# Regrouping of the dilated-attention and stick-breaking units in the planned step list

A Trainium2 kernel in raw Bass, reviewed for correctness before it was run.

## The reference

~~~python
import jax, jax.numpy as jnp
from jax import lax
import numpy as np
D_MODEL = 1024
BATCH = 1
SEQ = 512
DEPTH = 2
HEAD_DIM = 64
N_HEADS_SB = 4
N_HEADS_FOX = 4
DIL_PATTERNS = ((128, 1), (512, 4), (2048, 16))
N_HEADS_PER_DIL = 4
N_HEADS_DIL = N_HEADS_PER_DIL * len(DIL_PATTERNS)
N_HEADS_MEM = 4
N_MEM = 256
N_BRANCH = 4
Q_BLOCK = 128
ROPE_THETA = 10000.0
EPS = 1e-6
NEG_BIG = -1e4
W_SB = N_HEADS_SB * HEAD_DIM
W_FOX = N_HEADS_FOX * HEAD_DIM
W_DILQKV = N_HEADS_DIL * HEAD_DIM
W_DIL = N_HEADS_PER_DIL * HEAD_DIM
W_MEM = N_HEADS_MEM * HEAD_DIM
IN_SPLITS = (W_SB,) * 4 + (W_FOX,) * 4 + (N_HEADS_FOX,) + (W_DILQKV,) * 3 + (W_DIL, W_MEM, W_MEM, N_BRANCH * D_MODEL)
D_IN = 4 * W_SB + 4 * W_FOX + N_HEADS_FOX + 3 * W_DILQKV + W_DIL + 2 * W_MEM + N_BRANCH * D_MODEL
kernel_name = 'hybrid_sb_fox_dilated_mem_gated'
F32 = jnp.float32
def rms_norm(x, g):
    x32 = x.astype(F32)
    y = x32 * lax.rsqrt(jnp.mean(x32 * x32, axis=-1, keepdims=True) + EPS)
    return (y * g.astype(F32)).astype(x.dtype)
def heads(t, n):
    return t.reshape(t.shape[:-1] + (n, HEAD_DIM))
def rope(x):
    S = x.shape[1]
    half = HEAD_DIM // 2
    inv = ROPE_THETA ** (-jnp.arange(half, dtype=F32) / half)
    ang = jnp.arange(S, dtype=F32)[:, None] * inv[None, :]
    cos = jnp.cos(ang)[None, :, None, :]
    sin = jnp.sin(ang)[None, :, None, :]
    x32 = x.astype(F32)
    x1, x2 = x32[..., :half], x32[..., half:]
    return jnp.concatenate([x1 * cos - x2 * sin, x2 * cos + x1 * sin], axis=-1).astype(x.dtype)
def stick_breaking_attention(q, k, v):
    B, S, H, _ = q.shape
    q = q * HEAD_DIM ** -0.5
    nb = S // Q_BLOCK
    outs = []
    for i in range(nb):
        n = i + 1
        qb = q[:, i * Q_BLOCK:(i + 1) * Q_BLOCK]
        kb, vb = k[:, :n * Q_BLOCK], v[:, :n * Q_BLOCK]
        z = jnp.einsum('bqhd,bkhd->bhqk', qb, kb, preferred_element_type=F32)
        qpos = i * Q_BLOCK + jnp.arange(Q_BLOCK)
        valid = jnp.arange(n * Q_BLOCK)[None, :] < qpos[:, None]
        z = jnp.where(valid, z, NEG_BIG).reshape(B, H, Q_BLOCK, n, Q_BLOCK)
        log_keep = jax.nn.log_sigmoid(-z)
        r_local = lax.cumsum(log_keep, axis=4, reverse=True)
        totals = r_local[..., 0]
        r_later = lax.cumsum(totals, axis=3, reverse=True) - totals
        a = jnp.exp(z + r_local + r_later[..., None]).reshape(B, H, Q_BLOCK, n * Q_BLOCK)
        outs.append(jnp.einsum('bhqk,bkhd->bqhd', a.astype(v.dtype), vb))
    return jnp.concatenate(outs, axis=1)
def forgetting_attention(q, k, v, log_f):
    B, S, H, _ = q.shape
    q = q * HEAD_DIM ** -0.5
    nb = S // Q_BLOCK
    Fk = jnp.transpose(lax.cumsum(log_f, axis=1), (0, 2, 1))[:, :, None, :]
    outs = []
    for i in range(nb):
        n = i + 1
        qb = q[:, i * Q_BLOCK:(i + 1) * Q_BLOCK]
        kb, vb = k[:, :n * Q_BLOCK], v[:, :n * Q_BLOCK]
        s = jnp.einsum('bqhd,bkhd->bhqk', qb, kb, preferred_element_type=F32) - Fk[..., :n * Q_BLOCK]
        qpos = i * Q_BLOCK + jnp.arange(Q_BLOCK)
        valid = jnp.arange(n * Q_BLOCK)[None, :] <= qpos[:, None]
        p = jax.nn.softmax(jnp.where(valid, s, -jnp.inf), axis=-1)
        outs.append(jnp.einsum('bhqk,bkhd->bqhd', p.astype(v.dtype), vb))
    return jnp.concatenate(outs, axis=1)
def dilated_window_attention(q, k, v, window, dilation):
    B, S, H, _ = q.shape
    scale = HEAD_DIM ** -0.5
    n_back = window // dilation
    L = S // dilation
    nb = -(-L // Q_BLOCK)
    Lp = nb * Q_BLOCK
    Bd = B * dilation
    def strided(t):
        t = t.reshape(B, L, dilation, H, HEAD_DIM).transpose(0, 2, 1, 3, 4)
        return t.reshape(Bd, L, H, HEAD_DIM)
    def band(t):
        t = jnp.pad(strided(t), ((0, 0), (Q_BLOCK, Lp - L), (0, 0), (0, 0)))
        t = t.reshape(Bd, nb + 1, Q_BLOCK, H, HEAD_DIM)
        return jnp.concatenate([t[:, :-1], t[:, 1:]], axis=2)
    qs = jnp.pad(strided(q), ((0, 0), (0, Lp - L), (0, 0), (0, 0))).reshape(Bd, nb, Q_BLOCK, H, HEAD_DIM)
    kb, vb = band(k), band(v)
    s = jnp.einsum('bnqhd,bnkhd->bnhqk', qs, kb, preferred_element_type=F32) * scale
    i = jnp.arange(Q_BLOCK)[:, None]
    c = jnp.arange(2 * Q_BLOCK)[None, :]
    dist = i + Q_BLOCK - c
    u_key = (jnp.arange(nb) * Q_BLOCK - Q_BLOCK)[:, None, None] + c[None]
    valid = (dist >= 0) & (dist <= n_back) & (u_key >= 0)
    s = jnp.where(valid[None, :, None], s, -jnp.inf)
    m = jnp.max(s, axis=-1, keepdims=True)
    p = jnp.exp(s - m)
    denom = jnp.sum(p, axis=-1, keepdims=True)
    o = jnp.einsum('bnhqk,bnkhd->bnqhd', (p / denom).astype(v.dtype), vb)
    lse = (m + jnp.log(denom))[..., 0]
    def unstrided(t):
        t = t[:, :L].reshape((B, dilation, L) + t.shape[2:])
        return jnp.swapaxes(t, 1, 2).reshape((B, S) + t.shape[3:])
    o = unstrided(o.reshape(Bd, Lp, H, HEAD_DIM))
    lse = unstrided(jnp.swapaxes(lse, 2, 3).reshape(Bd, Lp, H))
    return o, lse
def dilated_mixture(q, k, v):
    outs, lses = [], []
    for g, (window, dilation) in enumerate(DIL_PATTERNS):
        sl = slice(g * N_HEADS_PER_DIL, (g + 1) * N_HEADS_PER_DIL)
        o, lse = dilated_window_attention(q[:, :, sl], k[:, :, sl], v[:, :, sl], window, dilation)
        outs.append(o)
        lses.append(lse)
    w = jax.nn.softmax(jnp.stack(lses), axis=0)
    o = jnp.sum(w[..., None] * jnp.stack(outs).astype(F32), axis=0)
    return o.astype(q.dtype)
def memory_cross_attention(q, km, vm):
    s = jnp.einsum('bqhd,bmhd->bhqm', q, km, preferred_element_type=F32) * HEAD_DIM ** -0.5
    p = jax.nn.softmax(s, axis=-1)
    return jnp.einsum('bhqm,bmhd->bqhd', p.astype(vm.dtype), vm)
def hybrid_layer(x, mem, ln_g, mem_ln_g, qk_g, w_in, b_forget, w_mem_kv,
                 w_br_sb, w_br_fox, w_br_dil, w_br_mem, w_out):
    B, S, _ = x.shape
    h = rms_norm(x, ln_g)
    u = jnp.einsum('bsd,de->bse', h, w_in)
    split_idx = np.cumsum(IN_SPLITS)[:-1].tolist()
    (q_sb, k_sb, v_sb, z_sb, q_fx, k_fx, v_fx, z_fx, f_fx,
     q_dl, k_dl, v_dl, z_dl, q_mm, z_mm, gate_logits) = jnp.split(u, split_idx, axis=-1)
    o_sb = stick_breaking_attention(heads(q_sb, N_HEADS_SB), heads(k_sb, N_HEADS_SB),
                                    heads(v_sb, N_HEADS_SB)).reshape(B, S, W_SB)
    log_f = jax.nn.log_sigmoid((f_fx + b_forget).astype(F32))
    o_fx = forgetting_attention(rms_norm(heads(q_fx, N_HEADS_FOX), qk_g[0]),
                                rms_norm(heads(k_fx, N_HEADS_FOX), qk_g[1]),
                                heads(v_fx, N_HEADS_FOX), log_f).reshape(B, S, W_FOX)
    o_dl = dilated_mixture(rope(rms_norm(heads(q_dl, N_HEADS_DIL), qk_g[2])),
                           rope(rms_norm(heads(k_dl, N_HEADS_DIL), qk_g[3])),
                           heads(v_dl, N_HEADS_DIL)).reshape(B, S, W_DIL)
    mkv = jnp.einsum('bmd,de->bme', rms_norm(mem, mem_ln_g), w_mem_kv)
    km, vm = jnp.split(mkv, 2, axis=-1)
    o_mm = memory_cross_attention(rms_norm(heads(q_mm, N_HEADS_MEM), qk_g[4]),
                                  rms_norm(heads(km, N_HEADS_MEM), qk_g[5]),
                                  heads(vm, N_HEADS_MEM)).reshape(B, S, W_MEM)
    y_sb = jnp.einsum('bsc,cd->bsd', o_sb * jax.nn.silu(z_sb), w_br_sb)
    y_fx = jnp.einsum('bsc,cd->bsd', o_fx * jax.nn.silu(z_fx), w_br_fox)
    y_dl = jnp.einsum('bsc,cd->bsd', o_dl * jax.nn.silu(z_dl), w_br_dil)
    y_mm = jnp.einsum('bsc,cd->bsd', o_mm * jax.nn.silu(z_mm), w_br_mem)
    g = jax.nn.sigmoid(gate_logits.astype(F32)).astype(x.dtype).reshape(B, S, N_BRANCH, D_MODEL)
    merged = g[:, :, 0] * y_sb + g[:, :, 1] * y_fx + g[:, :, 2] * y_dl + g[:, :, 3] * y_mm
    return x + jnp.einsum('bsd,de->bse', merged, w_out)
def setup_inputs(seed: int = 0) -> dict:
    key = jax.random.key(seed)
    ks = jax.random.split(key, 13)
    def nrm(k, shape, fan_in):
        return jax.random.normal(k, shape, F32) * fan_in ** -0.5
    return {
        'x': jax.random.normal(ks[0], (BATCH, SEQ, D_MODEL), F32),
        'mem': jax.random.normal(ks[1], (BATCH, N_MEM, D_MODEL), F32),
        'ln_gain': 1.0 + 0.02 * jax.random.normal(ks[2], (DEPTH, D_MODEL), F32),
        'mem_ln_gain': 1.0 + 0.02 * jax.random.normal(ks[3], (DEPTH, D_MODEL), F32),
        'qk_gain': 1.0 + 0.02 * jax.random.normal(ks[4], (DEPTH, 6, HEAD_DIM), F32),
        'w_in': nrm(ks[5], (DEPTH, D_MODEL, D_IN), D_MODEL),
        'b_forget': jax.random.uniform(ks[6], (DEPTH, N_HEADS_FOX), F32, 2.0, 6.0),
        'w_mem_kv': nrm(ks[7], (DEPTH, D_MODEL, 2 * W_MEM), D_MODEL),
        'w_br_sb': nrm(ks[8], (DEPTH, W_SB, D_MODEL), W_SB),
        'w_br_fox': nrm(ks[9], (DEPTH, W_FOX, D_MODEL), W_FOX),
        'w_br_dil': nrm(ks[10], (DEPTH, W_DIL, D_MODEL), W_DIL),
        'w_br_mem': nrm(ks[11], (DEPTH, W_MEM, D_MODEL), W_MEM),
        'w_out': nrm(ks[12], (DEPTH, D_MODEL, D_MODEL), D_MODEL),
    }
def reference(x, mem, ln_gain, mem_ln_gain, qk_gain, w_in, b_forget, w_mem_kv,
              w_br_sb, w_br_fox, w_br_dil, w_br_mem, w_out):
    for l in range(DEPTH):
        x = hybrid_layer(x, mem, ln_gain[l], mem_ln_gain[l], qk_gain[l], w_in[l], b_forget[l],
                         w_mem_kv[l], w_br_sb[l], w_br_fox[l], w_br_dil[l], w_br_mem[l], w_out[l])
    return x
_drawn_inputs = setup_inputs
def setup_inputs(seed=0):
    import zlib
    import numpy as np
    out = dict(_drawn_inputs(seed))
    spreads = {}
    factors = {'ln_gain': 5.208, 'mem_ln_gain': 8.0, 'qk_gain': 8.0}
    for name, (base, spread) in spreads.items():
        noise = np.random.default_rng([zlib.crc32(name.encode()), seed]).standard_normal(out[name].shape)
        drawn = base * np.exp(spread * noise) if base else spread * noise
        out[name] = __import__('jax').numpy.asarray(drawn.astype(out[name].dtype))
    for name, factor in factors.items():
        out[name] = (out[name] * factor).astype(out[name].dtype)
    return out
~~~

## The kernel before

This version passed the check below.

Parts that the change does not touch are left out, as marked.

~~~python
from contextlib import ExitStack
import concourse.bass as bass
import numpy as np
from concourse import mybir
P = 128
D = 1024
S = 512
MEM = 256
DEPTH = 2
KT = D // P
HALF = KT // 2
TT = S // P
HD = 64
NH = 4
NG = 3
STRIDE = 4
ROPE_THETA = 10000.0
EPS = 1e-6
NEG = -1e30
EXP_CAP = 1e19
F_LOW = 32
BY_CLASS = 64
RAW_SLOTS = 4
SPLIT_SLOTS = 4
EARLY = SPLIT_SLOTS - 1
P_SLOTS = 3
ROOM_AT_END = 4
ROOM = 5
CONST_LOADS = 3 + 2 * DEPTH
F32 = mybir.dt.float32
F32R = mybir.dt.float32r
ALU = mybir.AluOpType
ACT = mybir.ActivationFunctionType
AX = mybir.AxisListType
DIL, SB, MM, FOX = "dil", "sb", "mem", "fox"
BRANCHES = (DIL, SB, MM, FOX)
W = NH * HD
COLS = {
    SB: dict(q=0, k=W, v=2 * W, z=3 * W),
    FOX: dict(q=4 * W, k=5 * W, v=6 * W, z=7 * W, f=8 * W),
    DIL: dict(q=8 * W + NH, k=11 * W + NH, v=14 * W + NH, z=17 * W + NH),
    MM: dict(q=18 * W + NH, z=19 * W + NH),
}
GATE0 = 20 * W + NH
D_IN = GATE0 + 4 * D
GATE_ORDER = {SB: 0, FOX: 1, DIL: 2, MM: 3}
GAIN = {(FOX, "q"): 0, (FOX, "k"): 1, (DIL, "q"): 2, (DIL, "k"): 3, (MM, "q"): 4, (MM, "k"): 5}
OUT_BANK = (0, 1, 2, 0)
DIL_CHUNKS = 4
BLOCKS = {MM: (((0, 0, 2), (1, 2 * P, 2)), ((2, 0, 2), (3, 2 * P, 2))),
          FOX: (((3, 0, 4),), ((2, 0, 3), (0, 3 * P, 1)), ((1, 0, 2),))}
class Tile:
    def __init__(self, kind, branch, idx):
        self.kind, self.branch, self.idx = kind, branch, idx
        self.items = []
        self.n = 0
        self.width = MEM if kind in ("mk", "mv") else S
    @property
    def normed(self):
        return self.kind == "mk" or (self.kind in "qk" and self.branch != SB)
    @property
    def rope(self):
        return self.kind in "qk" and self.branch == DIL
    @property
    def raw(self):
        return self.kind not in ("g", "y", "o")
    @property
    def of_h(self):
        return self.kind not in ("mk", "mv", "y", "o")
def plan_layer():
    steps, tiles, stream = [], [], []
    def add(kind, *args):
        steps.append((kind, *args))
    def source(t):
        if t.kind in ("mk", "mv"):
            return [("kv", h, (t.idx + 2 * (t.kind == "mv")) * P) for h in range(2)]
        if t.kind == "g":
            return [("in", h, GATE0 + GATE_ORDER[t.branch] * D + t.idx * P) for h in range(2)]
        if t.kind == "y":
            return [(t.branch, 0, t.idx * P)]
        if t.kind == "o":
            return [("out", h, t.idx * P) for h in range(2)]
        return [("in", h, COLS[t.branch][t.kind] + t.idx * P) for h in range(2)]
    def source_tiles(item):
        return 2 if stream[item][0] in BRANCHES else HALF
    def new(kind, branch=None, idx=0):
        t = Tile(kind, branch, idx)
        t.n = len(tiles)
        for s in source(t):
            t.items.append(len(stream))
            stream.append(s)
        tiles.append(t)
        return t
    def row_scores(p):
        return [[("row", DIL, 2 * p + e, c + i) for i in range(2) for e in range(2)] for c in range(0, DIL_CHUNKS, 2)]
    def room():
        return [("room",)]
    def stick_breaking():
        order = [(p, j) for p in range(2) for j in reversed(range(TT))]
        def both(kind, s):
            return [(kind, *order[s], e) for e in range(2)]
        split = []
        for s in range(len(order) + 2):
            if s < len(order):
                yield both("sb_z", s) + both("sb_soft", s)
            if s == 0:
                yield room()
            if s >= 2:
                if s == len(order) + 1:
                    yield from [room()] * 2
                yield both("sb_pv", s - 2) + ([("pair", SB, order[s - 2][0])] if order[s - 2][1] == 0 else [])
                if order[s - 2][1] == 0:
                    split = [("og", SB, order[s - 2][0])]
            if 1 <= s <= len(order):
                yield from ([step] for step in both("sb_sum", s - 1))
            if s < len(order):
                yield both("sb_plus", s)
                yield split + room()
                split = []
                yield from [room()] * (TT - 1 - order[s][1])
        yield split
    def dilated():
        b = DIL
        order = [(p, c) for p in range(2) for c in range(DIL_CHUNKS)]
        later = []
        for s in range(len(order) + 1):
            unit = []
            if s < len(order):
                p, c = order[s]
                unit += [("col", b, 2 * p + e, c) for e in range(2)]
            for e in range(2):
                for _ in range(min(2, len(later)) if e else 0):
                    yield [later.pop(0)]
                if s >= 1:
                    p, c = order[s - 1]
                    h = 2 * p + e
                    unit.append(("pv", b, h, c))
                yield unit
                unit = []
                if s == 0 or c < DIL_CHUNKS - 1:
                    continue
                yield [("fin", b, h)]
                later += [("inv", b, h), ("room",), ("fin2", b, h)]
                if e:
                    later += [("pair", b, p), ("og", b, p)]
        yield from ([step] for step in later)
    def by_rows():
        order = [(b, p, i) for b in (MM, FOX) for p in range(2) for i in range(len(BLOCKS[b]))]
        def both(kind, s):
            return [(kind, *order[s], e) for e in range(2)]
        split = []
        for s in range(len(order) + 1):
            yield (both("rs", s) if s < len(order) else []) + (both("rt", s - 1) if s else [])
            if s < len(order):
                yield both("rd", s)
            if s:
                b, p, i = order[s - 1]
                last = i == len(BLOCKS[b]) - 1
                yield both("rv", s - 1) + split + ([("pair", b, p)] if last else [])
                split = [("og", b, p)] if last else []
        yield split
    waiting = {2: [], 3: [], 4: [], 5: []}
    def dense(group, others=(), lag=1):
        others = list(others)
        weight = sum(map(len, others))
        places = sum(source_tiles(n) for t in group for n in t.items)
        done = given = 0
        order = [(t, h, i) for t in group for h, item in enumerate(t.items) for i in range(source_tiles(item))]
        for t, h, i in order:
            item = t.items[h]
            if i == 0:
                add("split", item + SPLIT_SLOTS - 1)
            add("mm", t, h, i)
            done += 1
            while given * places < weight * done:
                unit = others.pop(0)
                steps.extend(unit)
                given += len(unit)
            if i < source_tiles(item) - 1:
                continue
            if h == 0:
                if waiting[2] and waiting[2][-1].normed:
                    add("low", waiting[2][-1])
                for r in waiting[5]:
                    add("post5", r)
                waiting[5] = []
                while waiting[2] and len(waiting[2]) >= max(lag, 1 + waiting[2][0].normed) and not (waiting[3] and waiting[3][-1].rope and waiting[2][0].rope):
                    waiting[3].append(waiting[2].pop(0))
                    add("post2", waiting[3][-1])
            if h == len(t.items) - 1:
                add("post1", t)
                for r in waiting[3]:
                    add("post3", r)
                for r in waiting[4]:
                    add("post4", r)
                waiting[5] = waiting[4]
                waiting[4] = [r for r in waiting[3] if r.rope]
                waiting[3] = []
                waiting[2].append(t)
    def pair_of(kind, b):
        return [new(kind, b, i) for i in range(2)]
    def named(*names):
        return [new(kind, MM if kind[0] == "m" else DIL, i) for kind, i in names]
    dense(named(("q", 0), ("k", 0), ("q", 2), ("k", 2), ("q", 4), ("k", 4), ("q", 1), ("k", 1)),
          [room(), [("x_sum",)]] + [room()] * 6 + [[("mem_square",)]] + [room()] * 2 + [[("mem_scale",)]] + [room()], lag=2)
    dense(named(("v", 0), ("q", 3), ("k", 3), ("v", 2), ("q", 5), ("k", 5), ("v", 4)),
          [room()] * 2 + [unit for c in range(4) for unit in
                          ([("mem_t", c)] + ([("mem_low", c - 1)] if c else []), room())] + [[("mem_low", 3)], room()], lag=2)
    dense(named(("v", 1), ("mk", 0), ("v", 3), ("mk", 1), ("v", 5), ("z", 0), ("mv", 0), ("z", 1), ("mv", 1)),
          [room()] * 2 + row_scores(0) + [room()] * 6 + row_scores(1) + [room()] * 3 + [[("max", DIL)]] + [room()] * 4, lag=2)
    dense([new(kind, SB, i) for i in range(2) for kind in "qkv"] + [new("f", FOX)] + pair_of("z", SB)
          + pair_of("z", MM) + pair_of("q", MM) + pair_of("k", FOX),
          [*dilated(), *stick_breaking()] + [room()] * ROOM_AT_END)
    dense(pair_of("q", FOX) + pair_of("v", FOX) + pair_of("z", FOX) + [new("g", DIL, dt) for dt in range(KT)],
          [room(), *by_rows()], lag=2)
    for dt in range(KT):
        dense([new("g", SB, dt)] + ([new("y", FOX, dt - 1)] if dt else []))
        dense([new("g", MM, dt), new("y", DIL, dt), new("y", SB, dt)])
        dense([new("g", FOX, dt), new("y", MM, dt)])
    dense([new("y", FOX, KT - 1)])
# ... lines 221 to 227 left out
class Signal:
    now = 0
    def __init__(self, sem, keys):
        self.sem = sem
        self.n = {k: i + 1 for i, k in enumerate(keys)}
        assert len(self.n) == len(keys)
    def of(self, key, ago=0):
        return self.sem, self.n[key] + (Signal.now - ago) * len(self.n)
    def before(self, key):
        n = self.of(key)[1] - 1
        return (self.sem, n) if n else None
class Ring:
# ... lines 240 to 242 left out
    def slot(self, user):
        return (self.at[user] + Signal.now * len(self.users)) % self.n
    def before(self, user):
        i = self.at[user] - self.n
# ... lines 247 to 268 left out
IDENT, ONES, HEADSUM, LATER, EARLIER, M_CAUSAL, M_STRICT, M_BAND, M_COMB_T, M_COMB = range(10)
def build(nc, x_in, mem_in_dram, ln_gain, mem_ln_gain, qk_gain, w_in, b_forget, w_mem_kv, w_br, w_out,
          c_square, c_pick, c_rope, out):
    steps, tiles, stream = plan_layer()
    n_items = len(stream)
    all_items = DEPTH * n_items
    of_kind = lambda kind: [s[1:] for s in steps if s[0] == kind]
    x_dram = nc.dram_tensor("x_scratch", (P, KT * S), F32, kind="Internal").ap()
    ctx = ExitStack()
    with ctx:
        def sb(name, shape, dt=F32):
            return ctx.enter_context(nc.sbuf_tensor(name, shape, dt))
        def bank(name):
            return ctx.enter_context(nc.psum_tensor(name, [P, 512], F32))
        def sem(name):
            return ctx.enter_context(nc.semaphore(name))
# ... lines 285 to 328 left out
        keep_hi, keep_lo = dk_hi, dk_lo
        og = {
            DIL: ([og_dil_hi[:, a, :] for a in range(2)], [og_dil_lo[:, a, :] for a in range(2)]),
            SB: ([dq_hi[:, 2 + a, :] for a in range(2)], [dq_lo[:, 2 + a, :] for a in range(2)]),
# ... lines 333 to 356 left out
        T = bank("turn")
        R = [bank("score0"), bank("score1")]
# ... lines 359 to 419 left out
        qk_hi_ready = signal("qk_hi_ready", [s[1].n for s in steps if (s[0] == "post1" and plain(s[1]))
                                             or (s[0] in ("post3", "post5") and s[1].normed and s[1].rope == (s[0] == "post5"))])
        qk_lo_ready = signal("qk_lo_ready", [s[1].n for s in steps if (s[0] == "post2" and plain(s[1]))
                                             or (s[0] in ("post3", "post5") and s[1].normed and s[1].rope == (s[0] == "post5"))])
        v_turned = signal("v_turned", v_tiles)
        v_ready = signal("v_ready", v_tiles)
# ... lines 426 to 459 left out
        o_ready = signal("o_ready", of_kind("fin2"))
        pair_gated = signal("pair_gated", of_kind("pair"))
        og_hi_ready = signal("og_hi_ready", of_kind("pair"))
        og_lo_ready = signal("og_lo_ready", of_kind("pair"))
        sbk = of_kind("sb_z")
        z_done = signal("z_done", sbk)
# ... lines 466 to 490 left out
        sig_ring = Ring(2, [(t.n, z_ready, t.n) if t.kind == "z" else (t.n, y_gated, tile_at["y", t.branch, t.idx])
                            for t in tiles if t.kind == "z" or (t.kind == "g" and t.branch != DIL)])
        square_ring = Ring(2, [(t.n, normed_ready, t.n) if t.normed else (t.n, f_sum, "softplus")
                               for t in tiles if t.normed or t.kind == "f"])
        normed_users, turned_users = [[], []], [[], []]
        for s in steps:
# ... lines 497 to 513 left out
        out_users = [[], [], []]
        in_other_bank = set([t.n for t in tiles if t.n in head_summed.n or t.n in v_turned.n
                             if t.branch == DIL or t.kind in ("mk", "mv")][1::2])
        for s in steps:
            if s[0] == "x_sum":
# ... lines 519 to 533 left out
            elif s[0] == "sb_z":
                score_users.append((s, z_kept, s[1:]))
            elif s[0] == "sb_sum":
                probs_users.append((s[1:], sb_pv_done, s[1:]))
                if s[2] == TT - 1:
# ... lines 539 to 582 left out
        def square_parts(t):
            i = square_ring.slot(t.n)
            if t.rope or t.kind == "mk":
                return [part[:, i, 0:t.width] for part in (og_dil_hi, og_dil_lo)]
            if t.kind == "q" and t.branch == FOX:
# ... lines 588 to 593 left out
        def halves_there(t):
            i = rope_tiles.index(t.n)
            return halves_in[i % 2], 64 * (Signal.now * len(rope_tiles) // 2 + i // 2 + 1)
        def token_stage(i):
            return (flat(raw[:, :, :]), flat(sig[:, :, :]), mem_tok[:, 0, :], mem_tok[:, 1, :])[i]
# ... lines 599 to 617 left out
        def _(sp):
# ... lines 619 to 652 left out
            for l in range(DEPTH):
                Signal.now = l
                for s in steps:
# ... lines 656 to 663 left out
                    if s[0] != "split":
                        continue
                    g = global_item(s[1])
                    if g + RAW_SLOTS < all_items:
# ... lines 668 to 670 left out
                    if s[1] == EARLY:
                        if l:
                            sp.wait_ge(*pair_gated.of(of_kind("pair")[-1], ago=1))
                        else:
                            sp.wait_ge(x_placed, 2 * TT)
# ... lines 676 to 698 left out
        def _(pe):
            def mm(o, lhsT, rhs, start=False, stop=False):
                return nc.tensor.matmul(o, lhsT, rhs, start=start, stop=stop, skip_group_check=True)
            def three(o, wh, wl, xh, xl, start, stop):
                mm(o, wh, xh, start=start)
                mm(o, wh, xl)
                return mm(o, wl, xh, stop=stop)
            def three_twice(both, start):
                for part in range(3):
                    for o, wh, wl, xh, xl in both:
                        mm(o, wl if part == 2 else wh, xl if part == 1 else xh, start=start and part == 0)
            def out_bank(i):
# ... lines 711 to 727 left out
            for l in range(DEPTH):
                Signal.now = l
                def operand(t, kt):
# ... lines 731 to 734 left out
                    if t.kind == "y":
                        once(og_lo_ready.of((t.branch, kt)))
                        return og[t.branch][0][kt], og[t.branch][1][kt]
                    if t.kind == "o":
                        once(last_m.of("lo") if kt == KT - 1 else m_lo_ready.of(kt))
# ... lines 740 to 761 left out
                for s in steps:
# ... lines 763 to 774 left out
                    elif kind == "out":
                        if l < DEPTH - 1:
                            continue
                        a = min(s[1], 1)
                        for i in range(TT):
                            if s[1] == 1:
# ... lines 781 to 797 left out
                    elif kind == "mm":
                        t, half, i = s[1:]
                        if (l, t.n) == (0, 0):
                            if (half, i) == (0, 0):
                                first_tile()
                            continue
                        g = global_item(t.items[half])
                        o = dense_bank[dense_ring.slot(t.n)][:, 0:t.width]
# ... lines 806 to 812 left out
                        wl = w_lo[:, g % SPLIT_SLOTS, i * P:(i + 1) * P]
                        start, stop = half == 0 and i == 0, half == len(t.items) - 1 and i == parts - 1
                        if t.kind == "f":
                            mm(o, wh, xh, start=start)
# ... lines 817 to 842 left out
                    elif kind == "row":
                        once((setup_pool, 5))
                        b, h, last_c = s[1:]
                        pair = h // 2
                        if h % 2 == 0 or last_c % 2 == 0:
                            continue
                        for c in (last_c - 1, last_c):
                            heads = [("row", b, h_, c) for h_ in (h - 1, h)]
                            for s_ in heads:
                                wait(pe, score_free(s_))
                            both = [(s_[2], rows_of(s_[2]), score_bank(s_)) for s_ in heads]
                            if c < 2:
                                qk_there("q", b, pair)
                                qk_there("k", b, pair)
                                for n, (qt, at) in enumerate((((1, 0), (2, 2 * P)), ((3, 0), (0, 2 * P)))[c]):
                                    first = max(qt - 1, 0)
                                    width = (qt - first + 1) * P
                                    for h_, r_, bank_ in both:
                                        last = mm(bank_[:, at:at + width], dq_hi[r_, pair, qt * P:(qt + 1) * P],
                                                  dk_hi[r_, pair, first * P:(qt + 1) * P], start=n == 0, stop=n == 1)
                                        if n == 1:
                                            last.then_inc(row_done.sem, 1)
                            else:
                                for i in range(2):
                                    r = 2 * (c - 2) + i
                                    for g in (1, 2):
                                        tile = 2 * g + pair
                                        qk_there("q", b, tile)
                                        qk_there("k", b, tile)
                                        at = (2 * i + g - 1) * P
                                        for h_, r_, bank_ in both:
                                            last = mm(bank_[:, at:at + P], dq_hi[r_, tile, r * P:(r + 1) * P],
                                                      dk_hi[r_, tile, r * P:(r + 1) * P], start=at == 0, stop=at == 3 * P)
                                            if at == 3 * P:
                                                last.then_inc(row_done.sem, 1)
                    elif kind == "max":
                        b = s[1]
                        pe.wait_ge(*row_max.of((b, NH - 1, DIL_CHUNKS - 1)))
                        for order in range(2):
                            wait(pe, (turn_ring, out_ring[2])[order].before(("max", b, order)))
# ... lines 883 to 885 left out
                    elif kind == "col":
                        b, h, c = s[1:]
                        pair = h // 2
                        if h % 2 == 0:
                            continue
                        heads = [("col", b, h_, c) for h_ in (h - 1, h)]
                        for s_ in heads:
                            wait(pe, score_free(s_))
                        once(max_ready.of(b))
                        both = [(s_[2], rows_of(s_[2]), score_bank(s_)) for s_ in heads]
                        qh, ql = q_of[b]
                        kh, kl = k_of[b]
                        def products(at, width, tile, keys, queries):
                            key_tile = tile + k_first[b]
                            three_twice([(o_[:, at:at + width], kh[r_, key_tile, keys], kl[r_, key_tile, keys],
                                          qh[r_, tile, queries], ql[r_, tile, queries]) for h_, r_, o_ in both], at == 0)
                        def less_maximum(h_, o, row, stop=False):
                            return mm(o, pick[:, h_:h_ + 1].to_broadcast((P, P)), row, stop=stop)
                        if c < 2:
                            for i in range(2):
                                j = 2 * c + i
                                at, end = 2 * i * P, min((j + 2) * P, S)
                                products(at, end - j * P, pair, slice(j * P, (j + 1) * P), slice(j * P, end))
                            for h_, r_, bank_ in both:
                                for i in range(2):
                                    j = 2 * c + i
                                    at, end = 2 * i * P, min((j + 2) * P, S)
                                    last = less_maximum(h_, bank_[:, at:at + end - j * P], negmax_r[:, j * P:end], stop=True)
                                    if i == 1:
                                        last.then_inc(col_done.sem, 1)
                        else:
                            g = c - 1
                            for r in range(STRIDE):
                                products(r * P, P, 2 * g + pair, slice(r * P, (r + 1) * P), slice(r * P, (r + 1) * P))
                            for h_, r_, bank_ in both:
                                less_maximum(NH + h_, bank_[:, :], negmax_r[:, :], stop=True).then_inc(col_done.sem, 1)
                    elif kind == "pv":
                        b, h, c = s[1:]
                        pair = h // 2
                        if c == 0:
                            wait(pe, out_ring[OUT_BANK[h]].before((b, h)))
# ... lines 927 to 930 left out
                        def values(v, i, tile):
                            once(v_ready.of(tile))
                            return (v[:, i, pair, 0:2, :] if h % 2 == 0 else v[:, i, pair, 1:3, :])\
                                .rearrange("p s c -> p (s c)")
                        if c < 2:
                            for i in range(2):
                                j = 2 * c + i
                                end = min((j + 2) * P, S)
                                last = mm(ob[:, j * P:end], values(vd[:, 0], j, tile_at["v", b, pair]),
                                          pr[:, 2 * i * P:2 * i * P + end - j * P], start=j == 0)
                        else:
                            g = c - 1
                            for r in range(STRIDE):
                                last = mm(ob[:, r:S:STRIDE], values(vd[:, g], r, tile_at["v", b, 2 * g + pair]),
                                          pr[:, r * P:(r + 1) * P], stop=g == 2)
                        last.then_inc(pv_done.sem, 1)
                    elif kind == "rs":
                        b, p, i, e = s[1:]
                        if e == 0:
                            continue
                        both = [(e_, rows_of(e_), R[score_ring.slot(("rs", b, p, i, e_))]) for e_ in range(2)]
                        qk_there("q", b, p)
                        qk_there("mk" if b == MM else "k", b, p)
# ... lines 954 to 958 left out
                        for n, (qt, at, parts) in enumerate(BLOCKS[b][i]):
                            queries, keys = slice(qt * P, (qt + 1) * P), slice(0, parts * P)
                            for part in range(3):
                                for e_, r_, o_ in both:
                                    last = mm(o_[:, at:at + parts * P], (ql if part == 2 else qh)[r_, p, queries],
                                              (kl if part == 1 else kh)[r_, key_tile, keys], start=n == part == 0)
                                    if b == MM and n == 1 and part == 2:
                                        last.then_inc(rs_done.sem, 1)
                        if b == FOX:
                            once(f_low.of(0))
                            for e_, r_, o_ in both:
                                h = 2 * p + e_
                                for qt, at, parts in BLOCKS[b][i]:
# ... lines 972 to 983 left out
                    elif kind == "rv":
                        b, p, i, e = s[1:]
                        if e == 0:
                            continue
                        keys = [(b, p, i, e_) for e_ in range(2)]
                        if i == 0:
# ... lines 990 to 995 left out
                        for n, (qt, at, k) in enumerate(blocks):
                            for e_, key in enumerate(keys):
                                last = mm(O[rows_of(e_), qt * P:(qt + 1) * P], v[:, k, p, 2 * e_, :],
                                          turned_probs[turned_probs_ring.slot(key)][:, at:at + P], start=i == n == 0)
                                if n == len(blocks) - 1:
                                    last.then_inc(rv_done.sem, 1)
                    elif kind == "sb_z":
                        p, j, e = s[1:]
                        if e == 0:
                            continue
                        qk_there("q", SB, p)
                        qk_there("k", SB, p)
# ... lines 1008 to 1014 left out
                        for o_ in banks:
                            mm(o_[:, 0:P], rc(IDENT), rc(M_STRICT), stop=True).then_inc(z_done.sem, 1)
                    elif kind == "sb_sum":
                        p, j, e = key = s[1:]
                        n = sb_n[key] % 4
# ... lines 1020 to 1025 left out
                    elif kind == "sb_pv":
# ... lines 1027 to 1033 left out
                        if e == 0:
                            continue
                        if j == TT - 1:
                            wait(pe, out_ring[0].before((SB, p)))
# ... lines 1038 to 1043 left out
        def _(act):
# ... lines 1045 to 1070 left out
            for l in range(DEPTH):
# ... lines 1072 to 1077 left out
                for s in steps:
                    kind = s[0]
                    if kind == "split":
                        g = global_item(s[1])
                        if g >= all_items:
                            continue
                        act.wait_ge(w_in_sem[g % RAW_SLOTS], 16 * (g // RAW_SLOTS + 1))
                        if g >= SPLIT_SLOTS:
# ... lines 1086 to 1089 left out
                    elif kind == "post1" and s[1].kind == "o":
                        if l == DEPTH - 1:
                            continue
                        kt = s[1].idx
                        act.wait_ge(*x_new.of(kt))
# ... lines 1095 to 1099 left out
                    elif kind == "out":
                        if l < DEPTH - 1 or s[1] == 1:
                            continue
                        a = s[1] // 2
                        for i in (1, 3):
# ... lines 1105 to 1221 left out
                    elif kind == "inv":
                        b, h = s[1:]
                        act.wait_ge(*pv_done.of((b, h, DIL_CHUNKS - 1)))
                        den = (O, A0, A1)[OUT_BANK[h]][den_rows(h), :]
                        wait(act, o_ready.before((b, h)))
# ... lines 1227 to 1229 left out
                        act.activation(inv, inv, ACT.Exp, scale=-1.0).then_inc(den_ready.sem, 1)
                    elif kind == "og":
                        key = s[1:]
                        act.wait_ge(*pair_gated.of(key))
                        act.activation(og[key[0]][0][key[1]], o_norm[:, :], ACT.Copy).then_inc(og_hi_ready.sem, 1)
                    elif kind == "sb_soft":
                        key = s[1:]
# ... lines 1237 to 1243 left out
                    elif kind == "sb_plus":
# ... lines 1245 to 1250 left out
                        act.activation(keep_hi[:, n % 4, w], sbs[n % 2][:, w], ACT.Copy).then_inc(plus_hi.sem, 1)
                    elif kind == "sb_sum":
                        key = s[1:]
                        n = sb_n[key]
# ... lines 1255 to 1260 left out
        def _(dve):
# ... lines 1262 to 1309 left out
            for l in range(DEPTH):
                Signal.now = l
                def cap(t):
                    dve.wait_ge(*sig_exp.of(t.n))
                    dve.tensor_scalar(sig_place(t), sig_place(t), EXP_CAP, 1.0, ALU.min, ALU.add)\
                        .then_inc(sig_capped.sem, 1)
                for s in steps:
                    kind = s[0]
                    if kind == "out":
                        if l < DEPTH - 1 or s[1] == 1:
                            continue
                        a = s[1] // 2
                        for i in (0, 2):
# ... lines 1323 to 1334 left out
                    elif kind == "post1":
# ... lines 1336 to 1365 left out
                        elif t.kind == "y" and t.branch == DIL:
# ... lines 1367 to 1369 left out
                            else:
                                dve.wait_ge(*og_lo_ready.of((FOX, 1)))
                                dve.wait_ge(*rv_done.of((FOX, 1, len(BLOCKS[FOX]) - 1, 1)))
                            dve.tensor_tensor(acc[t.idx % 2][:, :], bank_[:, :], sig_dil[:, t.idx, :], ALU.mult)\
                                .then_inc(y_gated.sem, 1)
# ... lines 1375 to 1385 left out
                        else:
# ... lines 1387 to 1390 left out
                            if l == DEPTH - 1:
                                continue
                            for kt in range(max(t.idx - 1, 0), t.idx if t.idx < KT - 1 else KT):
                                h_low(kt, l + 1)
# ... lines 1395 to 1455 left out
                    elif kind == "row":
# ... lines 1457 to 1462 left out
                        def masked(out_, a, mask):
                            part = by_tile[:, a:a + mask.shape[1], :]
                            return dve.tensor_tensor_reduce(out=part, in0=part, in1=mask, scale=-1.0, scalar=-NEG, op0=ALU.add,
                                                            op1=ALU.min, accum_out=out_)
                        if c == 0:
                            masked(negmax[:, 0, 1, h:h + 1], 0, banded)
# ... lines 1469 to 1476 left out
                    elif kind == "max":
# ... lines 1478 to 1486 left out
                        dve.tensor_tensor(natural(negmax_r[0:NH, :]), A1[0:NH, :].rearrange("p (r u) -> p r u", r=STRIDE),
                                          natural(normed[0:NH, :]), ALU.min).then_inc(max_natural.sem, 1)
                        dve.wait_ge(*max_natural.of(DIL))
                        dve.tensor_copy(negmax_r[BY_CLASS:BY_CLASS + NH, :].rearrange("p (r u) -> p r u", r=STRIDE),
# ... lines 1491 to 1540 left out
                    elif kind == "fin2":
# ... lines 1542 to 1546 left out
                        dve.tensor_tensor(o_norm[rows, :], src[rows, :], inv_den[rows, :], ALU.mult)\
                            .then_inc(o_ready.sem, 1)
                    elif kind == "pair":
                        b, p = key = s[1:]
                        z = silu_z[:, BRANCHES.index(b) % 2, p, :]
                        dve.wait_ge(*z_ready.of(tile_at["z", b, p]))
                        if b != DIL:
                            wait(dve, og_lo_ready.before(key))
                            dve.wait_ge(*(sb_pv_done.of((p, 0, 1)) if b == SB else rv_done.of((b, p, len(BLOCKS[b]) - 1, 1))))
                            dve.tensor_tensor(o_norm[:, :], O[:, :], z, ALU.mult).then_inc(pair_gated.sem, 1)
                        else:
                            dve.wait_ge(*o_ready.of((b, 2 * p + 1)))
                            dve.tensor_tensor(o_norm[:, :], o_norm[:, :], z, ALU.mult).then_inc(pair_gated.sem, 1)
                    elif kind == "sb_z":
# ... lines 1561 to 1572 left out
                        z = sbz[n % 4][:, w]
                        dve.scalar_tensor_tensor(out=sbt[n % 2][:, w], in0=z, scalar=-1.0, in1=z, op0=ALU.mult, op1=ALU.min)\
                            .then_inc(z_abs.sem, 1)
                    elif kind == "sb_plus":
# ... lines 1577 to 1582 left out
                        dve.scalar_tensor_tensor(out=sbs[n % 2][:, w], in0=sbz[n % 4][:, w], scalar=0.0,
                                                 in1=sbt[n % 2][:, w], op0=ALU.max, op1=ALU.add)\
                            .then_inc(plus_ready.sem, 1)
                    elif kind == "sb_sum":
                        p, j, e = key = s[1:]
                        n = sb_n[key]
# ... lines 1589 to 1593 left out
        def _(pool):
# ... lines 1595 to 1612 left out
            for l in range(DEPTH):
                Signal.now = l
                for s in steps:
                    kind = s[0]
                    if kind == "split":
                        g = global_item(s[1])
                        if g >= all_items:
                            continue
                        if g >= SPLIT_SLOTS:
                            pool.wait_ge(w_used, g - SPLIT_SLOTS + 1)
# ... lines 1623 to 1653 left out
                    elif kind == "post3" and s[1].kind == "y" and s[1].branch == FOX and not last_y(s[1]):
                        t = s[1]
                        pool.wait_ge(*m_hi_ready.of(t.idx))
                        pool.tensor_tensor(m_lo[t.idx], acc[t.idx % 2][:, :], f(m_hi[t.idx]), ALU.subtract)\
                            .then_inc(m_lo_ready.sem, 1)
                    elif kind == "og":
                        b, p = key = s[1:]
                        pool.wait_ge(*og_hi_ready.of(key))
                        pool.tensor_tensor(og[b][1][p], o_norm[:, :], f(og[b][0][p]), ALU.subtract)\
                            .then_inc(og_lo_ready.sem, 1)
                    elif kind == "sb_plus":
# ... lines 1665 to 1670 left out
def kernel(x, mem, ln_gain, mem_ln_gain, qk_gain, w_in, b_forget, w_mem_kv,
           w_br_sb, w_br_fox, w_br_dil, w_br_mem, w_out):
    import concourse.bacc as bacc
    from concourse.bass_utils import run_bass_kernel_spmd
    def features_down(g):
        return np.asarray(g).reshape(DEPTH, KT, P).transpose(0, 2, 1)
# ... lines 1677 to 1688 left out
    ap = {k[3:]: nc.dram_tensor(k, v.shape, mybir.dt.from_np(v.dtype), kind="ExternalInput").ap()
          for k, v in arrays.items()}
    result = nc.dram_tensor("result", (S, D), F32, kind="ExternalOutput").ap()
# ... lines 1692 to 1701 left out
~~~

## The change

The change hands out the attention work in larger units between the dense matmuls. In the dilated branch, the value products of both heads of a pair join the next score products in one unit. The normalisation steps of finished heads then follow, up to four single-step units per trip. In the stick-breaking branch, both heads' suffix-sum steps become one unit, so the independent work of the two heads sits side by side on every engine.

~~~diff
--- before.py
+++ after.py
@@ -111,9 +111,9 @@
                 yield both("sb_pv", s - 2) + ([("pair", SB, order[s - 2][0])] if order[s - 2][1] == 0 else [])
                 if order[s - 2][1] == 0:
                     split = [("og", SB, order[s - 2][0])]
             if 1 <= s <= len(order):
-                yield from ([step] for step in both("sb_sum", s - 1))
+                yield both("sb_sum", s - 1)
             if s < len(order):
                 yield both("sb_plus", s)
                 yield split + room()
                 split = []
@@ -121,29 +121,30 @@
         yield split
     def dilated():
         b = DIL
         order = [(p, c) for p in range(2) for c in range(DIL_CHUNKS)]
-        later = []
+        later, ends = [], []
         for s in range(len(order) + 1):
             unit = []
             if s < len(order):
                 p, c = order[s]
                 unit += [("col", b, 2 * p + e, c) for e in range(2)]
             for e in range(2):
-                for _ in range(min(2, len(later)) if e else 0):
-                    yield [later.pop(0)]
                 if s >= 1:
                     p, c = order[s - 1]
                     h = 2 * p + e
                     unit.append(("pv", b, h, c))
-                yield unit
-                unit = []
-                if s == 0 or c < DIL_CHUNKS - 1:
-                    continue
+                    if c == DIL_CHUNKS - 1:
+                        ends.append(h)
+            yield unit
+            for _ in range(min(4, len(later))):
+                yield [later.pop(0)]
+            for h in ends:
                 yield [("fin", b, h)]
                 later += [("inv", b, h), ("room",), ("fin2", b, h)]
-                if e:
-                    later += [("pair", b, p), ("og", b, p)]
+                if h % 2:
+                    later += [("pair", b, h // 2), ("og", b, h // 2)]
+            ends = []
         yield from ([step] for step in later)
     def by_rows():
         order = [(b, p, i) for b in (MM, FOX) for p in range(2) for i in range(len(BLOCKS[b]))]
         def both(kind, s):
~~~

## The check

The check is the build for the chip, then a run in the instruction-level simulator with its race detector on. The run must end, and the outputs must be finite and agree with the reference within bounds. The ways it can end:

A. it passes
B. a data race: two accesses to the same memory (SBUF, PSUM or DRAM) that nothing orders, a PSUM bank conflict among them
C. a semaphore race: a wait that different increments can meet, or an increment or clear that is not ordered with a wait and can change what the wait sees
D. deadlock or hang: instructions wait on each other for ever, whether the build finds the cycle, the simulator stops, or the run times out
E. NaN or inf turns up in an output or on the way
F. wrong values: finite, but they differ from the reference by more than the check allows
G. a read of memory that was never written or still holds another tile's data, or an access out of bounds
H. the build refuses the kernel: no space, an operand or instruction that the hardware rules do not allow, or a check of the builder such as low-precision accumulation
I. the chip stops the program with an error

## The review, before the run

Every engine walks the same `steps` list and meets the others only through semaphores. A step may therefore wait only for work that the other engines can reach without waiting, directly or through others, for what the waiting engine does after that wait. The change adds no instruction and alters no semaphore or operand, so order is what has to be checked.

**Output bank O, heads 0 and 3 of the dilated branch (least trust).** `OUT_BANK = (0, 1, 2, 0)` gives both heads bank O. At `c == 0`, PE executes `wait(pe, out_ring[OUT_BANK[h]].before((b, h)))`. Head 3 must therefore wait until head 0 has released O.

That release cannot precede `inv` of head 0. ACT reads `den = (O, A0, A1)[OUT_BANK[h]][den_rows(h), :]` there. The release is probably `o_ready`, raised in `fin2`. The ring's list is not shown, but any release that protects this read needs ACT to have reached `inv`.

The old order popped two `later` units before the odd head's `pv`. At s=4 these were `inv 0` and room. At s=5 they were `fin2 0` and `inv 1`, and `pv` of head 3, chunk 0 followed. The release came first.

The new s=5 unit is `col 2, col 3, pv 2 c0, pv 3 c0`, and `inv 0`, room, `fin2 0`, `inv 1` come after it. What lies between decides the matter:

- The group has 15 tiles of 8 matmuls, so `places` = 120.
- The weight is 52 (dilated) + 107 (stick-breaking) + 5 = 164.
- After 14 matmuls both `fin` steps are out and `given` = 20.
- At matmul 15, 2400 < 2460, so the s=5 unit goes out and `given` = 24.
- At 16 and 17, 2880 exceeds 2624 and 2788, so nothing goes out.
- At 18, 2880 < 2952, so `inv 0` goes out.
- `fin2 0` follows at 20.

Matmul 16 is the last of the SB `k` 0 tile and of its second weight item. Between the s=5 unit and `inv 0`, the list holds `mm` 16, `post1` of that tile, then `split` for item n+3 before `mm` 17, where n is the item starting there.

The split reuses the slot of item n-1. Pool's visible form is `pool.wait_ge(w_used, g - SPLIT_SLOTS + 1)`, which is n. ACT has the same guard, `if g >= SPLIT_SLOTS`, with its body left out. Item n-1 is finished only by matmul 16.

The cycle closes:

- PE stands at `pv 3 c0`, waiting for head 0 to release O.
- The release needs ACT's `inv 0`.
- ACT stands earlier, at the split (or at `post1`), waiting for matmul 16.
- Matmul 16 follows `pv 3 c0` in PE's stream.

If DVE handles `post1` and the release is `o_ready`, `fin2 0` is stuck behind `post1` as well. PE cannot skip ahead: by the Trainium skill's TensorE page, matmuls run in program order and only weight loads are pulled forward. Layer 0 already meets this.

**Probability slots.** With three slots, head 3 chunk 1 reuses the slot of head 2 chunk 0. PE issues that `pv` after both `col` products and before the blocked `pv`, so DVE passes this point, and ACT after it. Safe.

**Score banks.** Each new pair of `col` products needs the previous pair's masked scores copied out of the banks, and these copies need only earlier `pv` steps. Safe.

**Banks A0 and A1.** Heads 1 and 2 are the only dilated heads whose `pv` output is on these banks. Safe within the branch.

**Stick-breaking.** `pv(s-2)` is still listed before `sum(s-1)`, so the slot that the second sum needs is released earlier. Merging two adjacent units removes the steps between them, matmuls as well as `post` and `split` steps, and what the second sum waits for is still listed before it. Safe.

**Counts and keys.** Dilated still gives 16 `col`, 16 `pv`, 4 each of `fin`, `inv`, room and `fin2`, and 2 each of `pair` and `og`. `ends` is cleared every trip, and `h // 2` replaces `p` correctly. Signals and rings are numbered from the same list, so increments and waits still agree.

**Numerics, shapes and first writes.** Operands, start flags and masks are unchanged.

Chances: A 6%, B 2%, C 1%, D 86%, E 0.5%, F 1%, G 1%, H 2%, I 0.5%.

Forecast: D

## The result

The version deadlocked.

~~~text
DeadlockException: Deadlock detected!
simulate(): machine quiescent with 6 timeline(s) still parked — deadlock:
  core 0 I-11942: parked on SemWait { wait: SyncWait { sync_type: semaphore, id: 128, ant_name: Some("w_used"), wait_mode: sem_ge_imm, wait_value: Some(52), wait_reg: None }, receive_overhead_ns: 11 }
  core 0 I-14404: parked on SemWait { wait: SyncWait { sync_type: semaphore, id: 128, ant_name: Some("w_used"), wait_mode: sem_ge_imm, wait_value: Some(52), wait_reg: None }, receive_overhead_ns: 8 }
  core 0 I-2282: parked on SemWait { wait: SyncWait { sync_type: semaphore, id: 196, ant_name: Some("o_ready"), wait_mode: sem_ge_imm, wait_value: Some(1), wait_reg: None }, receive_overhead_ns: 12 }
  core 0 I-266: parked on SemWait { wait: SyncWait { sync_type: semaphore, id: 127, ant_name: Some("w_lo_ready"), wait_mode: sem_ge_imm, wait_value: Some(56), wait_reg: None }, receive_overhead_ns: 0 }
  core 0 I-8964: parked on SemWait { wait: SyncWait { sync_type: semaphore, id: 138, ant_name: Some("raw_ready"), wait_mode: sem_ge_imm, wait_value: Some(26), wait_reg: None }, receive_overhead_ns: 8 }
  core 0 I-8966: parked on DeviceAcquire { device: Engine { engine: Activation, component: WAIT_STAGE }, role: OTHER, parts: DeviceParts { mask: 65535, mode: 0 } }
  Core 0: PE waits for DVE, DVE waits for PE.
  Core 0: PE is stuck at I-2282 (EventSemaphore, just before kernel.py:702): o_ready (Sem196) is 0 and must be >= 1. DVE I-11945 (TensorTensor, kernel.py:1548) would add 1, but comes 2 instructions after I-11942, where DVE is stuck; 7 more instructions would add to it.
  Core 0: DVE is stuck at I-11942 (EventSemaphore, just before kernel.py:1362): w_used (Sem128) is 51 and must be >= 52. PE I-2287 (Matmult, kernel.py:702) would add 1, but comes 5 instructions after I-2282, where PE is stuck; 352 more instructions would add to it.
  Core 0: SP is stuck at I-266 (DMACopy, kernel.py:630): w_lo_ready (Sem127) is 55 and must be >= 56. PL I-14405 (TensorTensor, kernel.py:1610) would add 1, but comes 1 instruction after I-14404, where PL is stuck; 348 more instructions would add to it.
  Core 0: PL is stuck at I-14404 (EventSemaphore, just before kernel.py:1610): w_used (Sem128) is 51 and must be >= 52. PE I-2287 (Matmult, kernel.py:702) would add 1, but comes 5 instructions after I-2282, where PE is stuck; 352 more instructions would add to it.
[cut]
~~~

## The repair

A later version passed the same check. Against the failing version:

~~~diff
--- before.py
+++ after.py
@@ -130,26 +130,26 @@
                 unit += [("col", b, 2 * p + e, c) for e in range(2)]
             for e in range(2):
                 if s >= 1:
                     p, c = order[s - 1]
                     h = 2 * p + e
                     unit.append(("pv", b, h, c))
                     if c == DIL_CHUNKS - 1:
                         ends.append(h)
             yield unit
-            for _ in range(min(4, len(later))):
-                yield [later.pop(0)]
             for h in ends:
                 yield [("fin", b, h)]
                 later += [("inv", b, h), ("room",), ("fin2", b, h)]
                 if h % 2:
                     later += [("pair", b, h // 2), ("og", b, h // 2)]
             ends = []
+            for _ in range(min(4, len(later))):
+                yield [later.pop(0)]
         yield from ([step] for step in later)
     def by_rows():
         order = [(b, p, i) for b in (MM, FOX) for p in range(2) for i in range(len(BLOCKS[b]))]
         def both(kind, s):
             return [(kind, *order[s], e) for e in range(2)]
         split = []
         for s in range(len(order) + 1):
             yield (both("rs", s) if s < len(order) else []) + (both("rt", s - 1) if s else [])
             if s < len(order):
~~~

## Which parts matter

Each of these was run through the same check:

- only the part of the repair at lines 139 to 140 (from `for _ in range(min(4, len(later))):`) of the failing version: deadlocked, as before
- only the part of the repair at lines 147 to 147 (from `yield from ([step] for step in later)`) of the failing version: passed the check

## Why

**The waiter.** `OUT_BANK = (0, 1, 2, 0)` puts dilated heads 0 and 3 in bank O. At chunk 0, PE executes `wait(pe, out_ring[OUT_BANK[h]].before((b, h)))`. For head 3 this is the wait that the tool prints: `o_ready (Sem196) is 0 and must be >= 1`. The first increment of `o_ready` comes from `fin2` of head 0 on DVE.

**The old order.** At s=5 the old generator yielded the unit holding `pv` of head 2. It then popped `fin2 0` and `inv 1`, and only then yielded `pv` of head 3. The release stood ahead of the wait.

**The failing order.** `unit.append(("pv", b, h, c))` now runs for both heads before a single `yield unit`, and the pop loop follows it. At s=4 that loop finds `later` empty, because the `fin` lines fill it afterwards. At s=5 the unit with `pv` of head 3 goes out first, and `inv 0`, room, `fin2 0`, `inv 1` go out after it.

That inversion alone makes no cycle. What lies between the two does:

- The group has 120 places and weight 52 + 107 + 4 = 163, since `ROOM_AT_END` is 4; the review's 164 puts these steps in the same places.
- The s=5 unit goes out after matmul 15 of the group.
- `inv 0` goes out after matmul 18 and `fin2 0` after matmul 20.
- Between them stand matmul 16, `post1` of the SB `k` 0 tile, and a split before matmul 17.

**The tool's numbers.** The three earlier groups use 16 + 14 + 18 = 48 weight items. SB `q` 0 uses items 49 and 50, and `k` 0 uses 51 and 52. Matmul 16 ends item 52.

- PE stands at I-2282. The five instructions up to I-2287 fit the two matmuls of `pv` chunk 0 and the three of matmul 16. I-2287 would bring `w_used` to 52.
- DVE is stuck just before line 1362, inside `post1`, needing `w_used` 52. Its `fin2` instruction (line 1548) comes later in its stream.
- Pool waits for the same 52: its split is for the 56th item, `g` = 55 counted from 0, and `g - SPLIT_SLOTS + 1` is 52. SP waits for the `w_lo_ready` that Pool would raise.
- Of the remaining two timelines, the tool names Activation for I-8966, and I-8964 is ACT by elimination. `raw_ready` 26 fits the `post1` of `k` 0, the 26th raw tile, so ACT does not reach `inv 0` either.

In code order, PE's `o_ready` wait precedes matmul 16, and DVE's wait for matmul 16 precedes `fin2 0`. Neither can move.

**The repair.** The pop loop added after `ends = []` is the cure, and alone it passed. At s=4 it pops `inv 0`, room, `fin2 0`, `inv 1` right after the two `fin` steps. By the same count, `fin2 0` then follows matmul 17, and the s=5 unit follows matmul 18. The PE work that DVE and ACT need to reach the release is now listed before PE's wait. This removes the cycle and does not merely quiet the checker.

Deleting the earlier pop loop has no part in it. Alone it deadlocked, since all of `later` then trails the whole dilated loop. With the new loop present the deletion changes nothing: the old loop would take the four leftovers at s=5, where `ends` is empty and the new loop takes the same four. By that count both versions make one step list.

The merged `sb_sum` unit stayed in the passing version, so it is not a cause.

**Not settled.** The definitions of `out_ring` and `raw_ready` are left out, so their links rest on semaphore names and counts. The old order, which popped between the two heads' `pv`, passed; other places for the pop loop, such as before `yield unit`, were not run.

## On a chip

It would hang on a chip as well: PE waits for `o_ready` and DVE for `w_used`, each behind the other in an in-order stream. This rests on the code, the tool's message and the Trainium skill's page on debugging hangs, which names an unsatisfiable set of semaphore waits as a cause of hangs; no chip run is shown.

## The review in hindsight

The forecast was right, and for the cause that the tool reports. The deciding step was to ask not only whether the release comes after the wait, but "What lies between decides the matter". Running the pacing loop with numbers placed matmul 16, `post1` and the split between `pv 3 c0` and `inv 0`. The weight was taken as 164 where the code gives 163 (`ROOM_AT_END` is 4, not 5), a slip that moves none of these steps. The tool's `w_used` 51 against 52 is that matmul.

The release was correctly guessed as `o_ready` although the ring's list is left out.

The main chain was drawn through ACT, "at the split (or at `post1`), waiting for matmul 16", with DVE as a condition. The tool names the DVE cycle directly, and ACT, by elimination, waits on `raw_ready`. Both routes were written down and hedged, so this is a difference of emphasis, not an error.

## What to carry to other kernels

When a step list shared by several in-order engines is regrouped, take every buffer that is used again and find its release and its next user's wait in the new order. A release listed after the wait is fatal if the releasing engine must first pass a wait on work that the waiting engine does only later. Run the pacing arithmetic to see which steps fall between the two. A loop that drains a queue before the same trip fills it delivers the work one trip late.
